# A change to a kernel

A Trainium2 kernel in raw Bass. Each change is traced through the code before it is run; then its result is given, and at the end why.

## The inputs

From the reference program:

~~~python
D_MODEL = 1024
BATCH = 1
SEQ = 512
DEPTH = 1
N_MEM = 256
A_HEADS = 4
A_HEAD_DIM = 64
A_V_DIM = 2 * A_HEAD_DIM
B_GROUPS = ((128, 1), (512, 4), (2048, 16))
B_HEADS_PER_GROUP = 4
B_HEAD_DIM = 128
C_HEADS = 4
C_HEAD_DIM = 128
N_BRANCHES = 3
BRANCH_WIDTH = 512
D_FF = -(-8 * D_MODEL // (3 * 256)) * 256
Q_BLOCK = 128
EPS = 1e-6
ALIBI_MAX_BIAS = 8.0
A_QK_COLS = A_HEADS * 2 * A_HEAD_DIM
A_V_COLS = A_HEADS * A_V_DIM
B_COLS = len(B_GROUPS) * B_HEADS_PER_GROUP * B_HEAD_DIM
C_Q_COLS = C_HEADS * C_HEAD_DIM
IN_SIZES = (A_QK_COLS, A_QK_COLS, A_V_COLS, B_COLS, B_COLS, B_COLS, C_Q_COLS)
D_IN = sum(IN_SIZES)
DEPTH_2 = 2
CHUNK = 64
D_MIX = D_MODEL
D_A = D_MIX // 2
D_B = D_MIX - D_A
HGRN_KDIM = 128
HGRN_HEADS = D_A // HGRN_KDIM
HGRN_VDIM = D_A // HGRN_HEADS
POOL_WINDOWS = (2, 4, 8, 16)
POOL_GROUPS = len(POOL_WINDOWS)
POOL_CH = D_B // POOL_GROUPS
D_IN_2 = 4 * D_A + D_B
D_FF_2 = ((8 * D_MODEL // 3) + 127) // 128 * 128
XA_HEADS = 4
def setup_inputs(seed=0):
    out = dict(first_inputs(seed))
    for name, value in second_inputs(seed + 1).items():
        if name != "x":
            out[name + "_2"] = value
    return out
def setup_inputs(seed=0):
    import zlib
    import numpy as np
    out = dict(_drawn_inputs(seed))
    spreads = {}
    factors = {'b_gate': 8.0,
     'a_q_norm': 4.396,
     'a_k_norm': 4.758,
     'a_lambda_k1': 8.0,
     'a_lambda_q2': 8.0,
     'a_subln': 4.902,
     'b_q_norm': 8.0,
     'b_k_norm': 8.0,
     'mem_norm': 8.0,
     'c_q_norm': 8.0,
     'c_k_norm': 8.0,
     'norm_ffn': 2.847,
     'xa_norm_2': 5.387,
     'mem_norm_2': 3.686,
     'ffn2_norm_2': 4.833}
    for name, (base, spread) in spreads.items():
        noise = np.random.default_rng([zlib.crc32(name.encode()), seed]).standard_normal(out[name].shape)
        drawn = base * np.exp(spread * noise) if base else spread * noise
        out[name] = __import__('jax').numpy.asarray(drawn.astype(out[name].dtype))
    for name, factor in factors.items():
        out[name] = (out[name] * factor).astype(out[name].dtype)
    return out
~~~

## The kernel

This version passes the check below. Parts that the changes do not touch are left out, as marked.

~~~python
import math
from contextlib import ExitStack
import numpy as np
import concourse.bass as bass
from concourse import mybir
P = 128
F32 = mybir.dt.float32
F32R = mybir.dt.float32r
U8 = mybir.dt.uint8
ACT = mybir.ActivationFunctionType
ALU = mybir.AluOpType
AX = mybir.AxisListType
T = 512
NT = T // P
D = 1024
DC = D // P
NM = 256
NF = 2816 // P
EPS = 1e-6
NHEAD = 4
# ... lines 21 to 26 stand in the diff
KB = 1024
def column_plan():
    plan, at = {}, 0
# ... lines 30 to 40 left out
class Schedule:
    def __init__(self):
        self.steps = []
        self.units = []
        self.njobs = 0
# ... lines 46 to 52 stand in the diff
        if kind in ("refresh", "memfresh", "hsq"):
            a["sq"] = self.nsq % SQS
            a["sq_free"] = self.sq_reader.get(a["sq"])
            self.nsq += 1
            self.sq_reader[a["sq"]] = (("hsum", a["id"]) if kind == "hsq" else
                                       ("xs" if kind == "refresh" else "ms", (a["n"], a["m"])))
        if kind in ("refresh", "memfresh") and a["m"] == 0:
# ... lines 60 to 69 stand in the diff
    def job(self, tile0, nk, /, **a):
        j = self.njobs
        self.njobs += 1
        self.step("job", j=j, tile0=tile0, nk=nk, **a)
        norms, self.norms = self.norms, []
        for kind, n in norms:
            self.step(kind, n=n)
        self.step("evac", j=j, tile0=tile0, nk=nk, **a)
        self.flush()
        return j
    def column(self, name, l, column, /, **a):
        t0 = len(self.units) * UT
        self.unit(name, l, [(k, column) for k in range(DC)])
        return self.job(t0, DC, **a)
# ... lines 84 to 89 left out
def spread(work, slots):
    state = [0, 0]
    def fill():
        state[1] += 1
        upto = len(work) * min(state[1], slots) // slots
        while state[0] < upto:
            state[0] += 1
            work[state[0] - 1]()
    return fill
def build_schedule():
    s = Schedule()
    step, column = s.step, s.column
    step("setup")
# ... lines 103 to 108 stand in the diff
        s.defer(lambda: step("hnorm", id=id, src=src, gain=gain, ones=ones, n=n, dim=dim, sq=sq))
    def vturn(**a):
        s.defer(lambda: step("vturn", **a))
    needx = {k: [("xl", (0, k))] for k in range(DC)}
    for h in range(NHEAD):
        for w, (c, g) in enumerate((("Q", "a_q_norm"), ("K", "a_k_norm"))):
            j = column("w_in", 0, 4 * w + h, rhs="x", n=T, evac="scale", dst=("A" + c, h), need=needx)
            needx = {}
            hnorm(("A" + c, h), ("A" + c, h), g, "halves", T, 64, [("evac", j)])
        j = column("w_in", 0, 8 + h, rhs="x", n=T, evac="scale", dst=("VT", h % 2), free=[("v", ("A", h - 2))] if h >= 2 else [])
        vturn(id=("A", h), src=("VT", h % 2), nt=NT, dst=("AV", h), need=("evac", j))
# ... lines 120 to 148 stand in the diff
                for m in (2 * jj, 2 * jj + 1):
                    gate_chunk(n, m, gate_dst(m))
# ... lines 151 to 156 left out
    def b_jobs(h):
        out = []
        for g in range(3):
            for w, (c, gain) in enumerate((("Q", "b_q_norm"), ("K", "b_k_norm"))):
                def go(g=g, w=w, c=c, gain=gain):
                    dst = (f"B{c}{h % 2}", g)
                    free = [("score", b_tiles[h - 2][-1]["i"])] if h >= 2 else []
# ... lines 164 to 171 left out
                      dfree=[("pv", b_tiles[h - 2][-1]["i"])] if h >= 2 else [])
            out.append(go)
        return out
    b_tiles = [[dict(kind="B", h=h, t=t, need=[("hn", (f"B{c}{g}", h)) for c in "QK" for g in range(3)],
                     need_v=[("v", ("B", h, g)) for g in range(3)]) for t in range(NT)] for h in range(NHEAD)]
    a_tiles = [dict(kind="A", h=h, t=t, need=[("hn", ("AQ", h)), ("hn", ("AK", h))], need_v=[("v", ("A", h))])
               for h in range(NHEAD) for t in range(NT)]
# ... lines 179 to 214 left out
        vturn(id=("C", h), src=("VT", h % 2), nt=NM // P, dst=("CV", h), need=("evac", j))
    gates_c = [lambda m=m: gate_chunk(2, m, ("GC", m)) for m in range(DC)]
    gates_c[0]()
    attend([dict(kind="C", h=h, t=t, need=[("hn", ("CQ", h)), ("hn", ("CK", h))], need_v=[("v", ("C", h))])
            for h in range(NHEAD) for t in range(NT)], gates_c[1:])
# ... lines 220 to 223 left out
        need = {k: [("ylo", k)] for k in range(DC)} if m == 0 else {}
# ... lines 225 to 241 left out
    for l in range(LAYERS):
# ... lines 243 to 245 left out
        needx = {k: [("xl", (norm, k))] for k in range(DC)}
# ... lines 247 to 298 left out
        rest = heads_out(0)
        first, second = memory(1 + l, 1, f"mem_norm_2_{l}"), []
        rest[0]()
        rest[1]()
        jk = []
# ... lines 304 to 322 left out
        rest = heads_out(1)
# ... lines 324 to 335 left out
        s.norms.append(("rstd", norm))
        needx, jq = {k: [("xl", (norm, k))] for k in range(DC)}, {}
        queries = []
# ... lines 339 to 353 stand in the diff
            j = column("xa_wo_2", l, m, rhs="xo", n=T, evac="resid", m=m, c=1.0, need=need)
            step("refresh", n=norm, m=m, gain=f"ffn2_norm_2_{l}", need=("evac", j))
# ... lines 356 to 375 left out
RAISES = {
# ... lines 377 to 379 left out
    "dve": ["setup", "xs", "xl", "rstd", "ms", "ml", "rstdm", "evac", "x", "hrec", "hn", "max", "nmax", "pn", "pvd",
            "olo", "y", "ylo", "fg", "fu", "fm", "fhh", "fhl", "fin", "hprep", "qkt", "lvd", "ho", "hgated",
# ... lines 382 to 393 stand in the diff
        def sig(name, key=None):
            counts.mark(name, key)
            last[engine_of[name]] = (sems[name], counts.now[name])
            return sems[name], 1
        def on(name, key=None):
            return sems[name], counts.value(name, key)
# ... lines 400 to 403 left out
        def fixed(name, shape, dt=F32):
            size = int(np.prod(shape[1:])) * (1 if dt == U8 else 4)
            t = nc.alloc_sbuf_tensor_at(name, shape, dt, offset=top[0])
            top[0] += (size + 31) // 32 * 32
            return t
# ... lines 409 to 411 left out
        X = fixed("x_res", [P, DC, T])
        xh_at = top[0]
        XH = fixed("x_hi", [P, DC, T], F32R)
        XL = fixed("x_lo", [P, DC, T], F32R)
# ... lines 416 to 419 left out
        cols = fixed("cols", [P, NCOL])
        ones = fixed("ones", [P, P])
        halves = fixed("halves", [P, P])
# ... lines 423 to 429 stand in the diff
            assert arena + kb * KB + size <= nc.sbuf_usable_end, (name, kb, size, nc.sbuf_usable_end - arena)
            return nc.alloc_sbuf_tensor_at(name, shape, dt, offset=arena + int(kb * KB))
        masks_f = area("masks_f", 0, [P, 7, P])
        AQ, AK, AV = (area(n, o, [P, NHEAD, T]) for n, o in (("a_q", 0), ("a_k", 8), ("a_v", 16)))
        AO = area("a_out", 42, [P, NHEAD, T])
        OAH, OAL = (area(n, o, [P, NHEAD, T], F32R) for n, o in (("oa_hi", 0), ("oa_lo", 8)))
        BQ = [area(f"b_q{s}", o, [P, 3, T]) for s, o in ((0, 24), (1, 0))]
# ... lines 437 to 443 stand in the diff
        OCH, OCL = (area(n, o, [P, NHEAD, T], F32R) for n, o in (("oc_hi", 0), ("oc_lo", 8)))
        GC = area("gate_c", 54, [P, DC, T])
        MRAW = area("mem_raw", 16, [P, DC, NM])
# ... lines 447 to 449 left out
        ML2 = nc.alloc_sbuf_tensor_at("mem2_lo", [P, DC, NM], F32R, offset=xh_at + 8 * KB)
        def mem_tensors(n, m):
            if n == 0:
# ... lines 453 to 458 stand in the diff
        VT = area("vt_sb", 94, [P, 2, T])
        GT = area("gate_sb", 98, [P, 2, T])
# ... lines 461 to 464 left out
        HK = area("h_k", 8, [P, 2, T])
        HS = area("h_suf", 12, [P, 2, T])
        QT, KT = (area(n, o, [P, 2, T]) for n, o in (("h_qt", 16), ("h_kt", 20)))
# ... lines 468 to 479 left out
        XQ = area("x_q", 8, [P, DC, T])
        XK = area("x_k", 0, [P, DC, NM])
        XV = area("x_v", 24, [P, DC, NM])
        XOH, XOL = (area(n, o, [P, DC, T], F32R) for n, o in (("xo_hi", 32), ("xo_lo", 48)))
# ... lines 484 to 497 left out
        LAM = small[:, 4:5]
        def lb(l, m):
            return small[:, 28 + 8 * l + m:29 + 8 * l + m]
# ... lines 501 to 507 stand in the diff
        TR = flat[:, 2 * T:4 * T]
        O = PS[:, 7, :]
        def bank(j):
            return PS[:, 4 + j % 3, :]
        def job_done(a):
# ... lines 513 to 518 stand in the diff
        block = ctx.enter_context(nc.Block())
        @block.sync
        def _(sp):
            sp.dma_start(X[:, :, :], dram["x"]).then_inc(sems["d_x"], 16)
            step = RAW * RING
            def load(i, c):
                if not (isinstance(i, int) and i * step + c < RAW):
                    sp.wait_ge(sems["unit_ready"], i * step + (c - RAW + 1))
                src = dram["weights"][bass.ds(i * step + c, 1)].rearrange("a p n -> (a p) n")
                sp.dma_start(raw[c % RAW][:, :], src).then_inc(raw_landed[c % RAW], 16)
# ... lines 529 to 539 left out
            sp.wait_ge(sems["d_out"], 16 * DC)
# ... lines 541 to 565 left out
            for c in range(NU % step):
                split(NU // step, c, c + 1 < NU % step)
# ... lines 568 to 576 stand in the diff
                return pe.matmul(out, lo, xhi, start=False, stop=stop)
            def norm_sum(kind, norm):
# ... lines 579 to 581 left out
                wait_free("O")
# ... lines 583 to 585 left out
            for kind, a in SCHEDULE.steps:
                if kind == "setup":
                    pe.wait_ge(sems["d_consts"], 96)
# ... lines 589 to 594 left out
                elif kind == "job":
# ... lines 596 to 600 left out
                    for k in range(a["nk"]):
# ... lines 602 to 611 left out
                        mm = three(out, hi, lo, xhi[:, k, 0:n], xlo[:, k, 0:n], k == 0, k == a["nk"] - 1)
                        if c == UT - 1:
                            mm.then_inc(*sig("unit_free", tile // UT))
                        elif k == a["nk"] - 1:
                            mm.then_inc(*sig("job_mid", a["j"]))
                elif kind == "hnorm":
                    pe.wait_ge(*on("hsq", a["id"]))
                    wait_free("O")
                    lhs = halves if a["ones"] == "halves" else ones
                    pe.matmul(O[:, 0:a["n"]], lhs[:, :], SQ[:, a["sq"], 0:a["n"]], start=True, stop=True)\
                        .then_inc(*sig("hsum", a["id"]))
# ... lines 623 to 667 stand in the diff
                    for key in a["need_v"]:
                        pe.wait_ge(*on(*key))
                    wait_free("O")
                    if what == "A":
                        for c in range(NT):
                            mm = pe.matmul(O, AV[:, h, c * P:(c + 1) * P], PT[:, c, :], start=(c == 0), stop=(c == NT - 1))
                    elif what == "B":
                        v = BV[h % 2]
                        pe.matmul(O, v[:, 0, 0:P], PT[:, 0, :], start=True, stop=False)
                        for g in (1, 2):
                            for c in range(NT):
                                tt = slice(c * P, (c + 1) * P)
                                pe.matmul(O[:, tt], v[:, g, tt], PT[:, 3 + g, tt], start=False, stop=False,
                                          skip_group_check=True)
                        for c in range(1, NT):
                            mm = pe.matmul(O, v[:, 0, c * P:(c + 1) * P], PT[:, c, :], start=False, stop=(c == NT - 1))
                    elif what == "C":
                        for c in range(2):
                            mm = pe.matmul(O, CV[:, h, c * P:(c + 1) * P], PT[:, c, :], start=(c == 0), stop=(c == 1))
                    else:
# ... lines 688 to 705 stand in the diff
                                c = 2 * jj + w
                                pe.wait_ge(sems["unit_ready"], i * 4 + (u0 + c + 1))
                                if not isinstance(i, int):
                                    pe.wait_ge(sems[name], i * 2 + (first + jj - 1))
                                for k in range(DC):
# ... lines 711 to 714 left out
                                    mm = three(PS[:, c, :], whi[r][:, cc], wlo[r][:, cc], XH[:, k, :], XL[:, k, :],
                                               k == 0, k == DC - 1)
                                mm.then_inc(sems["unit_free"], 1)
                                if isinstance(i, int) and jj == 0 and w == 0:
                                    norm_sum("rstd", n)
                    gate_up(0)
                    with pe.Fori(1, NF // 2) as i:
# ... lines 722 to 733 stand in the diff
                        if 1 <= li <= 7:
                            size = 1 << (li - 1)
                            for c in range(NT):
                                def second(ap):
                                    return ap.rearrange("p (b two h) -> p b two h", two=2, h=size)[:, :, 1, :]
                                mm = pe.matmul(second(out[:, o + c * P:o + (c + 1) * P]), k[:, hh, c * P:(c + 1) * P],
# ... lines 740 to 747 left out
                        for sc, t0, t1, at in pairs:
                            w = (t1 - t0) * P
# ... lines 750 to 756 stand in the diff
                    pe.wait_ge(*on("v", (l, 2 * pr + hh)))
                    wait_free("O")
# ... lines 759 to 764 left out
                    for t, group in enumerate(terms):
                        for x, (sc, w) in enumerate(group):
                            mm = pe.matmul(O[:, t * P:(t + 1) * P], v[:, sc * P:(sc + 1) * P], w, start=(x == 0),
                                           stop=(x == len(group) - 1))
                    mm.then_inc(*sig("ho_mm", (l, 2 * pr + hh)))
# ... lines 770 to 773 left out
                    pe.wait_ge(sems["d_poolw"], 16 * (l + 1))
# ... lines 775 to 778 left out
        def _(act):
            def copy(out, in_, scale=1.0):
                return act.activation(out, in_, ACT.Copy, scale=scale)
# ... lines 782 to 785 left out
            for kind, a in SCHEDULE.steps:
# ... lines 787 to 789 left out
                        act.dma_start(t[tuple([slice(None)] * len(t.shape))], dram[name]).then_inc(sems["d_consts"], 16)
# ... lines 791 to 797 left out
                        act.wait_ge(sems["d_x"], 16)
                        act.wait_ge(sems["d_consts"], 96)
# ... lines 800 to 814 left out
                                .then_inc(sems["d_mem"], 16)
                elif kind == "memfresh":
                    n, m = a["n"], a["m"]
                    act.wait_ge(sems["d_mem"], 16 * (2 * n + 1))
# ... lines 819 to 832 left out
                elif kind == "hnorm":
# ... lines 834 to 837 left out
                    act.activation(sd[:, 0:a["n"]], O[:, 0:a["n"]], ACT.Sqrt, bias=EPS,
                                   scale=1.0 / a["dim"]).then_inc(*sig("hsd", a["id"]))
                    sd_reader[0] = a["id"]
                elif kind == "vturn":
                    act.wait_ge(*on("vt", a["id"]))
                    for key in a.get("dfree", []):
                        act.wait_ge(*on(*key))
                    copy(buf(a["dst"]), TR[:, 0:a["nt"] * P]).then_inc(*sig("v", a["id"]))
                elif kind == "gate":
                    act.wait_ge(*on(*a["need"]))
# ... lines 848 to 873 stand in the diff
                    i, t, nk = a["i"], a["t"], kinds[a["kind"]]
                    act.wait_ge(*on("turned", i))
                    if t == 0 and i:
                        act.wait_ge(*on("pv", i - 1))
                    copy(PT[:, 0:nk, t * P:(t + 1) * P],
                         TR[:, 0:nk * P].rearrange("p (c q) -> p c q", c=nk)).then_inc(*sig("pt", i))
                elif kind == "pv":
                    i, h, what = a["i"], a["h"], a["kind"]
                    if what == "X":
# ... lines 883 to 889 stand in the diff
                elif kind == "split":
                    for key in a["need"]:
                        act.wait_ge(*on(*key))
                    hi = (OAH if a["dst"][0] == "OA" else MIXH)[:, a["dst"][1], :]
                    copy(hi, buf(a["src"])).then_inc(*sig("ohi", a["id"]))
                elif kind == "evac" and a["evac"] == "branch" and a["b"] == 2:
                    act.wait_ge(*on("y", (2, a["m"])))
                    copy(YH[:, a["m"], :], X[:, a["m"], :]).then_inc(*sig("yhi", a["m"]))
                elif kind == "reload":
                    act.wait_ge(*on("ylo", DC - 1))
                    act.wait_ge(*own("act"))
                    act.dma_start(X[:, :, :], dram["x"]).then_inc(sems["d_reload"], 16)
# ... lines 902 to 928 left out
        def _(dve):
            def after_own():
                if "dve" in last:
                    dve.wait_ge(*own("dve"))
# ... lines 933 to 935 left out
            for kind, a in SCHEDULE.steps:
                if kind == "setup":
                    dve.wait_ge(sems["d_consts"], 96)
# ... lines 939 to 988 left out
                elif kind == "evac":
# ... lines 990 to 997 left out
                        dve.tensor_tensor(buf(a["dst"])[:, 0:a["n"]], out, r, ALU.mult).then_inc(*sig("evac", a["j"]))
                    elif a["evac"] == "resid":
                        if a["rhs"] == "y" and m == 0:
                            dve.wait_ge(sems["d_reload"], 16)
# ... lines 1002 to 1004 left out
                        dve.tensor_tensor(FG[:, :], out, X[:, m, :], ALU.add).then_inc(*sig("evac", a["j"]))
# ... lines 1006 to 1008 left out
                    else:
# ... lines 1010 to 1013 left out
                            dve.tensor_tensor(y, out, y, ALU.mult).then_inc(*sig("evac", a["j"]))
                        else:
                            g = buf(a["gate"])
                            dve.tensor_tensor(g, out, g, ALU.mult).then_inc(*sig("evac", a["j"]))
                            after_own()
                            dve.tensor_tensor(y, y, g, ALU.add).then_inc(*sig("y", (b, m)))
# ... lines 1020 to 1023 left out
                elif kind == "hnorm":
# ... lines 1025 to 1027 left out
                    dve.wait_ge(*on("hsd", a["id"]))
                    dve.reciprocal(rec[:, 0:n], sd[:, 0:n]).then_inc(*sig("hrec", a["id"]))
                    after_own()
                    dve.scalar_tensor_tensor(buf(a["src"]), buf(a["src"]), gain_of(a["gain"]), rec[:, 0:n],
# ... lines 1032 to 1041 stand in the diff
                    n = 1
# ... lines 1043 to 1071 stand in the diff
                    else:
                        dve.tensor_scalar(p, p, rs[:, 0:1], None, ALU.mult).then_inc(*sig("pn", i))
                elif kind == "pv":
                    h, what = a["h"], a["kind"]
                    after_own()
                    if what == "A":
# ... lines 1078 to 1084 stand in the diff
                                              ALU.subtract).then_inc(*sig("olo", key))
                    else:
                        hi, lo = parts["O" + what]
                        dve.wait_ge(*on("ohi", out_key(a)))
                        dve.tensor_tensor(lo[:, h, :], O, hi[:, h, :].bitcast(F32), ALU.subtract)\
                            .then_inc(*sig("olo", out_key(a)))
                elif kind == "split":
# ... lines 1092 to 1094 left out
                    dve.wait_ge(*on("ohi", a["id"]))
                    dve.tensor_tensor(lo[:, c, :], buf(a["src"]), hi[:, c, :].bitcast(F32), ALU.subtract)\
# ... lines 1097 to 1117 left out
                        dve.tensor_tensor(FU[:, :], PS[:, 2 * jj + 1, :], RSTD[:, :], ALU.mult).then_inc(sems["fu"], 1)
                        dve.wait_ge(sems["silu"], i * 2 + (silu0 + jj + 1))
                        dve.wait_ge(sems["fu"], at("fu"))
# ... lines 1121 to 1136 left out
                elif kind == "hprep":
                    l, pr = a["l"], a["pr"]
                    after_own()
                    dve.memset(HS[:, :, :], 1.0).then_inc(*sig("hprep", (l, pr, "s")))
                    for hh in range(2):
# ... lines 1142 to 1145 left out
                        dve.tensor_scalar(HF[pr][:, hh, :], HF[pr][:, hh, :], one_minus_lb(l, h), lb(l, h),
                                          ALU.mult, ALU.add).then_inc(*sig("hprep", (l, pr) if hh else (l, pr, "f")))
                elif kind == "level":
                    l, pr, li = a["l"], a["pr"], a["li"]
# ... lines 1150 to 1167 stand in the diff
                        after_own()
                        dve.tensor_tensor(s[:, :, 0, :], s[:, :, 0, :],
                                          b[:, :, 1, size - 1:size].broadcast_to([P, nb, size]), ALU.mult)\
                            .then_inc(*sig("qkt", (l, pr, "s", li)))
                        after_own()
                        dve.tensor_tensor(b[:, :, 1, :], b[:, :, 1, :],
                                          b[:, :, 0, size - 1:size].broadcast_to([P, nb, size]), ALU.mult)\
                            .then_inc(*sig("qkt", (l, pr, "p", li)))
                    src = S if li % 2 == 0 else TR
                    tiles = src.rearrange("p (c t) -> p c t", t=P)
# ... lines 1178 to 1180 left out
                    if li == 0:
                        dve.tensor_tensor(ad, tiles, ident[:, :].rearrange("p (a t) -> p a t", a=1)
                                          .broadcast_to([P, 2 * NT, P]), ALU.mult).then_inc(*sig("lvd", (l, pr, li)))
                    elif li <= 7:
# ... lines 1185 to 1188 left out
                        dve.copy_predicated(second(ad), mask, second(tiles)).then_inc(*sig("lvd", (l, pr, li)))
                    elif li == 8:
                        dve.tensor_copy(A128[:, :, :, :].rearrange("p a c t -> p a (c t)"),
                                        src.rearrange("p (a t) -> p a t", a=2)[:, :, 0:2 * P])\
                            .then_inc(*sig("lvd", (l, pr, li)))
# ... lines 1194 to 1199 stand in the diff
                    dve.wait_ge(*on("ho_mm", (a["l"], h)))
                    dve.tensor_copy(HO[a["pr"]][:, a["hh"], :], O).then_inc(*sig("ho", (a["l"], h)))
# ... lines 1202 to 1205 left out
                    dve.tensor_tensor(HO[a["pr"]][:, a["hh"], :], HO[a["pr"]][:, a["hh"], :], HG[a["pr"]][:, a["hh"], :], ALU.mult)\
# ... lines 1207 to 1232 left out
                elif kind == "final":
                    for m in range(DC):
                        after_own()
                        dve.scalar_tensor_tensor(X[:, m, :], X[:, m, :], col("final_norm_2", m), RSTD[:, :],
                                                 ALU.mult, ALU.mult).then_inc(*sig("fin", m))
# ... lines 1238 to 1243 left out
def distance_constants():
    pos = tokens_by_residue(np.arange(T))
    dist = np.abs(pos[:, None] - pos[None, :]).astype(np.float32)
# ... lines 1247 to 1253 stand in the diff
    for h in range(NHEAD):
        g0 = np.where(dist <= 64, -slopes_b[0, h] * dist, out_of).reshape(NT, P, T).transpose(1, 0, 2)
# ... lines 1256 to 1262 stand in the diff
    masks = []
    for li in range(7):
        h = 1 << li
# ... lines 1266 to 1271 left out
    bias_a, bias_b = distance_constants()
# ... lines 1273 to 1277 left out
    for u, (name, l, tiles) in enumerate(SCHEDULE.units):
# ... lines 1279 to 1307 left out
        dram = {k: nc.dram_tensor(f"in_{k}", a.shape, mybir.dt.from_np(a.dtype), kind="ExternalInput").ap()
                for k, a in arrays.items()}
# ... lines 1310 to 1316 left out
~~~

## The check

Each version is built for the chip and then run in the instruction-level simulator with its race detector on. The run must end, and the outputs must be finite and agree with the reference within bounds. A version can fail by a data race, a semaphore race, a deadlock, NaN or inf, wrong values, a read of memory that it has not written, or a refusal by the build. The simulator fills memory that was never written with NaN and refuses most reads of bytes that still belong to an earlier tile.

## Change 1, to the kernel above

~~~diff
--- before.py
+++ after.py
@@ -21,6 +21,8 @@
 UT = 8
 RAW = 3
 SQS = 2
+BIAS_SLOTS = 4
+SPS = 4
 RING = 4
 LAMBDA_INIT = 0.8 - 0.6 * math.exp(0.0)
 LAYERS = 2
@@ -46,7 +48,6 @@
         self.nsq = 0
         self.sq_reader = {}
         self.last_sum = None
-        self.nbias = 0
         self.norms = []
         self.later = []
     def step(self, kind, /, **a):
@@ -60,10 +61,6 @@
             a["ssum_free"] = self.last_sum
         if kind in ("rstd", "rstdm"):
             self.last_sum = ("sum", (kind, a["n"]))
-        if kind == "bias":
-            self.nbias += 1
-        if kind == "score":
-            a["nbias"] = self.nbias
         self.steps.append((kind, a))
     def unit(self, name, l, tiles):
         self.units.append((name, l, tiles))
@@ -103,6 +100,8 @@
     for m in range(DC):
         step("refresh", n=0, m=m, gain="norm_mix")
     s.norms.append(("rstd", 0))
+    for i in range(BIAS_SLOTS):
+        step("bias", kind="A", i=i, h=0, t=i)
     def hnorm(id, src, gain, ones, n, dim, need):
         step("hsq", id=id, src=src, n=n, need=need)
         sq = s.steps[-1][1]["sq"]
@@ -120,29 +119,41 @@
     def gate_chunk(n, m, dst, free=()):
         j = column("w_gate", 0, 8 * n + m, rhs="x", n=T, evac="scale", dst=dst, free=list(free))
         step("gate", n=n, m=m, dst=dst, need=("evac", j))
-    i = 0
+    ntiles = 0
     def attend(tiles, work, after_pv=None):
-        nonlocal i
-        fill = spread(work, 2 * len(tiles))
+        nonlocal ntiles
+        kind = tiles[0]["kind"]
+        ahead = 1 if kind in "AB" else 2
+        before = ntiles - 1
+        fill = spread(work, 20 if kind == "X" else 2 * len(tiles))
+        def turn(a):
+            step("turn", **a)
+            fill()
+            if a["t"] == NT - 1:
+                step("pv", **a)
+                if after_pv:
+                    after_pv(a["h"])
         for k, a in enumerate(tiles):
-            a["i"] = i
-            if a["t"] == 0 and a["kind"] in "AB":
-                step("bias", kind=a["kind"], h=a["h"], after=("nmax", i - 1) if i else None)
+            a["i"] = ntiles
+            if k < SPS and before >= 0:
+                a["before"] = before
+            if k >= ahead:
+                step("probs", **tiles[k - ahead])
             step("score", **a)
+            if kind in "AB":
+                bias(ntiles + BIAS_SLOTS)
             fill()
-            if k:
-                step("turn", **tiles[k - 1])
-                fill()
-                if a["t"] == 0:
-                    step("pv", **tiles[k - 1])
-                    if after_pv:
-                        after_pv(tiles[k - 1]["h"])
-            i += 1
-        fill()
-        step("turn", **tiles[-1])
-        step("pv", **tiles[-1])
-        if after_pv:
-            after_pv(tiles[-1]["h"])
+            if k >= ahead:
+                turn(tiles[k - ahead])
+            ntiles += 1
+        for a in tiles[-ahead:]:
+            step("probs", **a)
+        for a in tiles[-ahead:]:
+            turn(a)
+    def bias(i):
+        if i < 2 * NHEAD * NT:
+            kind, rest = ("A", i) if i < NHEAD * NT else ("B", i - NHEAD * NT)
+            step("bias", kind=kind, i=i, h=rest // NT, t=rest % NT)
     def branch(n, o, gate_dst, gates_done):
         for jj in range(DC // 2):
             if not gates_done:
@@ -339,15 +350,14 @@
         for c in range(DC):
             def go(c=c):
                 nonlocal needx
-                jq[c] = column("xa_wq_2", l, c, rhs="x", n=T, evac="scale", dst=("XQ", c), need=needx)
+                column("xa_wq_2", l, c, rhs="x", n=T, evac="scale", dst=("XQ", c), need=needx)
+                jq[c] = s.njobs - 1
                 needx = {}
             queries.append(go)
         for go in queries[:4]:
             go()
-        for h in range(NHEAD):
-            attend([dict(kind="X", h=h, t=t, l=l, need=[("evac", jq[2 * h + 1]), ("evac", jk[2 * h + 1])],
-                         need_v=[("v", ("X", l, 2 * h + 1))]) for t in range(NT)],
-                   {0: queries[4:6], 1: queries[6:7], 2: queries[7:8]}.get(h, []))
+        attend([dict(kind="X", h=h, t=t, l=l, need=[("evac", jk[2 * h + 1])], queries=(jq, 2 * h + 1),
+                     need_v=[("v", ("X", l, 2 * h + 1))]) for h in range(NHEAD) for t in range(NT)], queries[4:])
         norm += 1
         for m in range(DC):
             need = {k: [("olo", ("X", l, k))] for k in range(DC)} if m == 0 else {}
@@ -382,12 +392,13 @@
             "pooled", "ptmp"],
     "pool": ["unit_hi", "unit_ready"],
 }
-DMAS = ["d_x", "d_consts", "d_bias", "d_mem", "d_reload", "d_poolw", "d_out"]
+DMAS = ["d_x", "d_consts", "d_mem", "d_reload", "d_poolw", "d_out"]
 def program(nc, dram, counts):
     ctx = ExitStack()
     with ctx:
         sems = {n: ctx.enter_context(nc.semaphore(n)) for ns in RAISES.values() for n in ns}
         sems.update({n: ctx.enter_context(nc.semaphore(n)) for n in DMAS})
+        d_bias = [ctx.enter_context(nc.semaphore(f"d_bias{k}")) for k in range(BIAS_SLOTS)]
         raw_landed = [ctx.enter_context(nc.semaphore(f"raw_landed{k}")) for k in range(RAW)]
         engine_of = {n: e for e, ns in RAISES.items() for n in ns}
         last = {}
@@ -423,7 +434,7 @@
         ident = fixed("ident", [P, P])
         masks = fixed("masks", [P, 7, P], U8)
         poolrec = fixed("poolrec", [P, 4, 16])
-        small = fixed("small", [P, 64])
+        small = fixed("small", [P, 96])
         arena = top[0]
         def area(name, kb, shape, dt=F32):
             size = int(np.prod(shape[1:])) * 4
@@ -437,7 +448,7 @@
         BK = [area(f"b_k{s}", o + 6, [P, 3, T]) for s, o in ((0, 24), (1, 0))]
         BV = [area(f"b_v{s}", o + 12, [P, 3, T]) for s, o in ((0, 24), (1, 0))]
         OBH, OBL = (area(n, o, [P, NHEAD, T], F32R) for n, o in (("ob_hi", 42), ("ob_lo", 50)))
-        BIAS = area("bias", 58, [P, NT * 768])
+        BIAS = area("bias", 58, [P, BIAS_SLOTS, 768])
         CQ = area("c_q", 24, [P, NHEAD, T])
         CK = area("c_k", 32, [P, NHEAD, NM])
         CV = area("c_v", 36, [P, NHEAD, NM])
@@ -453,6 +464,7 @@
                 return MRAW[:, m, :], MH, ML
             return MRAW2[m // 4][:, m % 4, :], MH2, ML2
         SP = area("probs", 70, [P, 2, 1024])
+        SP4 = SP[:, :, :].rearrange("p a n -> p (a n)").rearrange("p (a n) -> p a n", a=SPS)
         PT = area("probs_t", 78, [P, 6, T])
         SD = area("sd", 90, [P, T])
         REC = area("rec", 92, [P, T])
@@ -501,7 +513,8 @@
         def one_minus_lb(l, m):
             return small[:, 32 + 8 * l + m:33 + 8 * l + m]
         def pair_of(first, i):
-            return small[:, first + 2 * (i % 2):first + 2 * (i % 2) + 2]
+            return small[:, first + 2 * (i % SPS):first + 2 * (i % SPS) + 2]
+        MAX, NEG_MAX, TOTAL, RECIP = 48, 56, 64, 72
         PS = ctx.enter_context(nc.psum_tensor("ps", [P, 8, T], F32))
         flat = PS[:, :, :].rearrange("p b n -> p (b n)")
         S = flat[:, 0:2 * T]
@@ -513,6 +526,10 @@
             end = a["tile0"] + a["nk"]
             return on("unit_free", end // UT - 1) if end % UT == 0 else on("job_mid", a["j"])
         jobs = [a for k, a in SCHEDULE.steps if k == "job"]
+        def probs(a):
+            return SP[:, a["i"] % 2, :] if a["kind"] in "AB" else SP4[:, a["i"] % SPS, :]
+        def score_bank(a):
+            return ((0, 1), S) if a["kind"] in "AB" else ((a["i"] % 2,), PS[:, a["i"] % 2, 0:NM])
         kinds = {"A": 4, "B": 6, "C": 2, "X": 2}
         def out_key(a):
             return ("X", a["l"], 2 * a["h"]) if a["kind"] == "X" else (a["kind"], a["h"])
@@ -568,9 +585,9 @@
         @block.tensor
         def _(pe):
             free = {}
-            def wait_free(slot):
-                if slot in free:
-                    pe.wait_ge(*on(*free[slot]))
+            def wait_free(*slots):
+                for step in {free[slot]: 1 for slot in slots if slot in free}:
+                    pe.wait_ge(*on(*step))
             def three(out, hi, lo, xhi, xlo, start, stop):
                 pe.matmul(out, hi, xhi, start=start, stop=False)
                 pe.matmul(out, hi, xlo, start=False, stop=False)
@@ -623,45 +640,52 @@
                     free["O"] = ("hsd", a["id"])
                 elif kind == "vturn":
                     pe.wait_ge(*on(*a["need"]))
-                    wait_free("T")
+                    wait_free("T0")
                     src = buf(a["src"])
                     for t in range(a["nt"]):
                         mm = pe.transpose(TR[:, t * P:(t + 1) * P], src[:, t * P:(t + 1) * P], ident[:, :])
                     mm.then_inc(*sig("vt", a["id"]))
-                    free["T"] = ("v", a["id"])
+                    free["T0"] = ("v", a["id"])
                 elif kind == "score":
                     i, h, t, what = a["i"], a["h"], a["t"], a["kind"]
                     if t == 0:
                         for key in a["need"]:
                             pe.wait_ge(*on(*key))
-                    wait_free("S")
+                        if what == "X":
+                            jq, c = a["queries"]
+                            pe.wait_ge(*on("evac", jq[c]))
+                    slots, sc = score_bank(a)
+                    wait_free(*(f"S{b}" for b in slots))
                     tt = slice(t * P, (t + 1) * P)
                     if what == "A":
                         for c in range(2):
                             r = slice(64 * c, 64 * c + 64)
-                            mm = pe.matmul(S[:, c * T:(c + 1) * T], AQ[r, h, tt], AK[r, h, :], start=True, stop=True)
+                            mm = pe.matmul(sc[:, c * T:(c + 1) * T], AQ[r, h, tt], AK[r, h, :], start=True, stop=True)
                     elif what == "B":
                         q, k = BQ[h % 2], BK[h % 2]
-                        pe.matmul(S[:, 0:T], q[:, 0, tt], k[:, 0, :], start=True, stop=True)
+                        pe.matmul(sc[:, 0:T], q[:, 0, tt], k[:, 0, :], start=True, stop=True)
                         for g in (1, 2):
                             o = T + (g - 1) * P
-                            mm = pe.matmul(S[:, o:o + P], q[:, g, tt], k[:, g, tt], start=True, stop=True)
+                            mm = pe.matmul(sc[:, o:o + P], q[:, g, tt], k[:, g, tt], start=True, stop=True)
                     elif what == "C":
-                        mm = pe.matmul(S[:, 0:NM], CQ[:, h, tt], CK[:, h, :], start=True, stop=True)
+                        mm = pe.matmul(sc, CQ[:, h, tt], CK[:, h, :], start=True, stop=True)
                     else:
                         for c in range(2):
-                            mm = pe.matmul(S[:, 0:NM], XQ[:, 2 * h + c, tt], XK[:, 2 * h + c, :],
+                            mm = pe.matmul(sc, XQ[:, 2 * h + c, tt], XK[:, 2 * h + c, :],
                                            start=(c == 0), stop=(c == 1))
                     mm.then_inc(*sig("score", i))
-                    free["S"] = ("nmax", i) if what in "AB" else ("exp", i)
+                    for b in slots:
+                        free[f"S{b}"] = ("nmax", i) if what in "AB" else ("exp", i)
                 elif kind == "turn":
                     i = a["i"]
                     pe.wait_ge(*on("pn", i))
-                    wait_free("T")
+                    wait_free("T0", "T1") if a["kind"] == "B" else wait_free("T0")
                     for c in range(kinds[a["kind"]]):
-                        mm = pe.transpose(TR[:, c * P:(c + 1) * P], SP[:, i % 2, c * P:(c + 1) * P], ident[:, :])
+                        mm = pe.transpose(TR[:, c * P:(c + 1) * P], probs(a)[:, c * P:(c + 1) * P], ident[:, :])
                     mm.then_inc(*sig("turned", i))
-                    free["T"] = ("pt", i)
+                    free["T0"] = ("pt", i)
+                    if a["kind"] == "B":
+                        free["T1"] = ("pt", i)
                 elif kind == "pv":
                     i, h, what = a["i"], a["h"], a["kind"]
                     pe.wait_ge(*on("pt", i))
@@ -688,18 +712,17 @@
                         for c in range(2):
                             mm = pe.matmul(O, XV[:, 2 * h, c * P:(c + 1) * P], PT[:, c, :], start=(c == 0), stop=(c == 1))
                         mm.then_inc(*sig("pv", (i, 0)))
-                        wait_free("T")
+                        wait_free("T1")
                         for c in range(2):
-                            mm = pe.matmul(TR[:, 0:T], XV[:, 2 * h + 1, c * P:(c + 1) * P], PT[:, c, :],
+                            mm = pe.matmul(TR[:, T:2 * T], XV[:, 2 * h + 1, c * P:(c + 1) * P], PT[:, c, :],
                                            start=(c == 0), stop=(c == 1))
-                        free["T"] = ("olo", ("X", a["l"], 2 * h + 1))
+                        free["T1"] = ("olo", ("X", a["l"], 2 * h + 1))
                     mm.then_inc(*sig("pv", i))
                     free["O"] = ("pvd", ("A", h)) if what == "A" else ("olo", out_key(a))
                 elif kind == "ffn":
                     n, u0 = a["n"], a["unit0"]
                     fg0, fu0 = counts.value("fg", ("base", n)), counts.value("fu", ("base", n))
-                    for slot in "ST":
-                        wait_free(slot)
+                    wait_free("S0", "S1", "T0", "T1")
                     def gate_up(i):
                         for jj in range(2):
                             for w, (name, first) in enumerate((("fg", fg0), ("fu", fu0))):
@@ -722,12 +745,13 @@
                         gate_up(i)
                     for u in range(2 * NF):
                         counts.mark("unit_free", u0 + u)
-                    free["S"] = free["T"] = ("fu", ("end", n))
+                    for slot in ("S0", "S1", "T0", "T1"):
+                        free[slot] = ("fu", ("end", n))
                 elif kind == "level":
                     l, pr, li = a["l"], a["pr"], a["li"]
-                    slot, out = ("S", S) if li % 2 == 0 else ("T", TR)
+                    slots, out = (("S0", "S1"), S) if li % 2 == 0 else (("T0", "T1"), TR)
                     pe.wait_ge(*on("hprep", (l, pr)) if li == 0 else on("qkt", (l, pr, li)))
-                    wait_free(slot)
+                    wait_free(*slots)
                     q, k = (HQ[pr], HK) if li == 0 else (QT, KT)
                     for hh in range(2):
                         o = hh * T
@@ -750,7 +774,8 @@
                             mm = pe.matmul(out[:, o + at * P:o + at * P + w], k[:, hh, sc * P:(sc + 1) * P],
                                            q[:, hh, t0 * P:t1 * P], start=True, stop=True)
                     mm.then_inc(*sig("lev", (l, pr, li)))
-                    free[slot] = ("lvd", (l, pr, li))
+                    for slot in slots:
+                        free[slot] = ("lvd", (l, pr, li))
                 elif kind == "hout":
                     l, pr, hh = a["l"], a["pr"], a["hh"]
                     pe.wait_ge(*on("lvd", (l, pr, 9)))
@@ -848,26 +873,26 @@
                     act.activation(buf(a["dst"]), buf(a["dst"]), ACT.Sigmoid,
                                    bias=col("b_gate", 8 * a["n"] + a["m"])).then_inc(*sig("gate", (a["n"], a["m"])))
                 elif kind == "bias":
-                    if a["after"]:
-                        act.wait_ge(*on(*a["after"]))
-                    w = NT * (T if a["kind"] == "A" else 768)
-                    act.dma_start(BIAS[:, 0:w], dram["bias" + a["kind"]][a["h"]]).then_inc(sems["d_bias"], 16)
+                    i, w = a["i"], T if a["kind"] == "A" else 768
+                    if i >= BIAS_SLOTS:
+                        act.wait_ge(*on("nmax", i - BIAS_SLOTS))
+                    act.dma_start(BIAS[:, i % BIAS_SLOTS, 0:w], dram["bias" + a["kind"]][a["h"], :, a["t"]])\
+                        .then_inc(d_bias[i % BIAS_SLOTS], 16)
                 elif kind == "score":
                     i, what = a["i"], a["kind"]
                     act.wait_ge(*on("nmax", i))
-                    nmx, tot = pair_of(48, i), pair_of(52, i)
+                    nmx, tot = pair_of(NEG_MAX, i), pair_of(TOTAL, i)
                     if what == "A":
                         for c in range(2):
-                            p = SP[:, i % 2, c * T:(c + 1) * T]
+                            p = probs(a)[:, c * T:(c + 1) * T]
                             act.activation(p, p, ACT.Exp, bias=nmx[:, c:c + 1], accum_out=tot[:, c:c + 1])\
                                 .then_inc(*sig("exp", i))
                     elif what == "B":
-                        p = SP[:, i % 2, 0:768]
+                        p = probs(a)[:, 0:768]
                         act.activation(p, p, ACT.Exp, bias=nmx[:, 0:1], accum_out=tot[:, 0:1]).then_inc(*sig("exp", i))
                     else:
-                        if i >= 2:
-                            act.wait_ge(*on("turned", i - 2))
-                        act.activation(SP[:, i % 2, 0:NM], S[:, 0:NM], ACT.Exp, bias=nmx[:, 0:1],
+                        act.wait_ge(*on("turned", a.get("before", i - SPS)))
+                        act.activation(probs(a)[:, 0:NM], score_bank(a)[1], ACT.Exp, bias=nmx[:, 0:1],
                                        scale=1.0 if what == "C" else 256 ** -0.5,
                                        accum_out=tot[:, 0:1]).then_inc(*sig("exp", i))
                 elif kind == "turn":
@@ -883,7 +908,7 @@
                         act.wait_ge(*on("pv", (i, 0)))
                         copy(XOH[:, 2 * h, :], O).then_inc(*sig("ohi", out_key(a)))
                         act.wait_ge(*on("pv", i))
-                        copy(XOH[:, 2 * h + 1, :], TR[:, 0:T]).then_inc(*sig("ohi", ("X", a["l"], 2 * h + 1)))
+                        copy(XOH[:, 2 * h + 1, :], TR[:, T:2 * T]).then_inc(*sig("ohi", ("X", a["l"], 2 * h + 1)))
                     elif what != "A":
                         act.wait_ge(*on("pv", i))
                         copy(parts["O" + what][0][:, h, :], O).then_inc(*sig("ohi", out_key(a)))
@@ -1032,10 +1057,10 @@
                                              ALU.mult, ALU.mult).then_inc(*sig("hn", a["id"]))
                 elif kind == "score":
                     i, t, what = a["i"], a["t"], a["kind"]
-                    mx, nmx = pair_of(44, i), pair_of(48, i)
-                    after_own()
-                    if t == 0 and what in "AB":
-                        dve.wait_ge(sems["d_bias"], 16 * a["nbias"])
+                    mx, nmx = pair_of(MAX, i), pair_of(NEG_MAX, i)
+                    after_own()
+                    if what in "AB":
+                        dve.wait_ge(d_bias[i % BIAS_SLOTS], 16 * (i // BIAS_SLOTS + 1))
                     if i >= 2 and what in "AB":
                         dve.wait_ge(*on("turned", i - 2))
                     dve.wait_ge(*on("score", i))
@@ -1043,29 +1068,29 @@
                     if what == "A":
                         n = 2
                         for c in range(2):
-                            dve.tensor_tensor_reduce(SP[:, i % 2, c * T:(c + 1) * T], S[:, c * T:(c + 1) * T],
-                                                     BIAS[:, t * T:(t + 1) * T], 1.0, -1e30, ALU.add, ALU.max,
+                            dve.tensor_tensor_reduce(probs(a)[:, c * T:(c + 1) * T], S[:, c * T:(c + 1) * T],
+                                                     BIAS[:, i % BIAS_SLOTS, 0:T], 1.0, -1e30, ALU.add, ALU.max,
                                                      mx[:, c:c + 1]).then_inc(*sig("max", i))
                     elif what == "B":
-                        dve.tensor_tensor_reduce(SP[:, i % 2, 0:768], S[:, 0:768], BIAS[:, t * 768:(t + 1) * 768],
+                        dve.tensor_tensor_reduce(probs(a)[:, 0:768], S[:, 0:768], BIAS[:, i % BIAS_SLOTS, :],
                                                  1.0, -1e30, ALU.add, ALU.max, mx[:, 0:1]).then_inc(*sig("max", i))
                     else:
-                        dve.tensor_reduce(mx[:, 0:1], S[:, 0:NM], AX.X, ALU.max).then_inc(*sig("max", i))
+                        dve.tensor_reduce(mx[:, 0:1], score_bank(a)[1], AX.X, ALU.max).then_inc(*sig("max", i))
                     after_own()
                     dve.tensor_scalar(nmx[:, 0:n], mx[:, 0:n], -(256 ** -0.5) if what == "X" else -1.0, None,
                                       ALU.mult).then_inc(*sig("nmax", i))
-                elif kind == "turn":
+                elif kind == "probs":
                     i, what = a["i"], a["kind"]
-                    tot, rs = pair_of(52, i), pair_of(56, i)
+                    tot, rs = pair_of(TOTAL, i), pair_of(RECIP, i)
                     n = 2 if what == "A" else 1
                     w = kinds[what] * P
                     after_own()
                     dve.wait_ge(*on("exp", i))
                     dve.reciprocal(rs[:, 0:n], tot[:, 0:n]).then_inc(*sig("ptmp", ("r", i)))
                     after_own()
-                    p = SP[:, i % 2, 0:w]
+                    p = probs(a)[:, 0:w]
                     if what == "A":
-                        q = SP[:, i % 2, T:2 * T]
+                        q = probs(a)[:, T:2 * T]
                         dve.tensor_scalar(q, q, rs[:, 1:2], LAM, ALU.mult, ALU.mult).then_inc(*sig("ptmp", ("q", i)))
                         after_own()
                         dve.scalar_tensor_tensor(p, p, rs[:, 0:1], q, ALU.mult, ALU.subtract).then_inc(*sig("pn", i))
@@ -1078,7 +1103,7 @@
                         dve.wait_ge(*on("pv", a["i"]))
                         dve.tensor_copy(AO[:, h, :], O).then_inc(*sig("pvd", ("A", h)))
                     elif what == "X":
-                        for c, src in ((0, O), (1, TR[:, 0:T])):
+                        for c, src in ((0, O), (1, TR[:, T:2 * T])):
                             key = ("X", a["l"], 2 * h + c)
                             dve.wait_ge(*on("ohi", key))
                             dve.tensor_tensor(XOL[:, 2 * h + c, :], src, XOH[:, 2 * h + c, :].bitcast(F32),
@@ -1150,18 +1175,6 @@
                     def blocks(t, h):
                         return t[:, :, :].rearrange("p a t -> p (a t)").rearrange("p (b two h) -> p b two h", two=2, h=h)
                     q, pre, size = HQ[pr], HF[pr], 1 << max(li - 1, 0)
-                    if li == 1:
-                        after_own()
-                        dve.tensor_tensor(QT[:, :, :], q[:, :, :], pre[:, :, :], ALU.mult)\
-                            .then_inc(*sig("qkt", (l, pr, "q", li)))
-                        dve.tensor_copy(KT[:, :, :], HK[:, :, :]).then_inc(*sig("qkt", (l, pr, li)))
-                    elif li > 1:
-                        after_own()
-                        dve.wait_ge(*on("lev", (l, pr, li - 1)))
-                        dve.tensor_tensor(blocks(QT, size)[:, :, 1, :], blocks(q, size)[:, :, 1, :],
-                                          blocks(pre, size)[:, :, 1, :], ALU.mult).then_inc(*sig("qkt", (l, pr, "q", li)))
-                        dve.tensor_tensor(blocks(KT, size)[:, :, 0, :], blocks(HK, size)[:, :, 0, :],
-                                          blocks(HS, size)[:, :, 0, :], ALU.mult).then_inc(*sig("qkt", (l, pr, li)))
                     if 1 <= li < 9:
                         b, s = blocks(pre, size), blocks(HS, size)
                         nb = 2 * T // (2 * size)
@@ -1194,6 +1207,19 @@
                     else:
                         dve.tensor_copy(A256[:, :, :, :].rearrange("p a c t -> p (a c t)"), src)\
                             .then_inc(*sig("lvd", (l, pr, li)))
+                    if li == 0:
+                        after_own()
+                        dve.tensor_tensor(QT[:, :, :], q[:, :, :], pre[:, :, :], ALU.mult)\
+                            .then_inc(*sig("qkt", (l, pr, "q", 1)))
+                        dve.tensor_copy(KT[:, :, :], HK[:, :, :]).then_inc(*sig("qkt", (l, pr, 1)))
+                    elif li < 9:
+                        size = 1 << li
+                        after_own()
+                        dve.tensor_tensor(blocks(QT, size)[:, :, 1, :], blocks(q, size)[:, :, 1, :],
+                                          blocks(pre, size)[:, :, 1, :], ALU.mult)\
+                            .then_inc(*sig("qkt", (l, pr, "q", li + 1)))
+                        dve.tensor_tensor(blocks(KT, size)[:, :, 0, :], blocks(HK, size)[:, :, 0, :],
+                                          blocks(HS, size)[:, :, 0, :], ALU.mult).then_inc(*sig("qkt", (l, pr, li + 1)))
                 elif kind == "hout":
                     h = 2 * a["pr"] + a["hh"]
                     after_own()
@@ -1247,7 +1273,7 @@
     out_of = np.float32(-1e30)
     slopes_a = [2.0 ** (-8.0 * (i + 1) / NHEAD) for i in range(NHEAD)]
     slopes_b = np.exp2(-8.0 * np.arange(1, 13, dtype=np.float32) / np.float32(12)).astype(np.float32).reshape(3, NHEAD)
-    bias_a = np.stack([(-np.float32(s) * dist).reshape(NT, P, T).transpose(1, 0, 2).reshape(P, -1) for s in slopes_a])
+    bias_a = np.stack([(-np.float32(s) * dist).reshape(NT, P, T).transpose(1, 0, 2) for s in slopes_a])
     sub = np.arange(P)
     rel = np.abs(sub[:, None] - sub[None, :])
     bias_b = []
@@ -1256,7 +1282,7 @@
         g1 = np.where(rel <= 64, -slopes_b[1, h] * (4 * rel).astype(np.float32), out_of)
         g2 = np.where(rel % 4 == 0, -slopes_b[2, h] * (4 * rel).astype(np.float32), out_of)
         rest = np.broadcast_to(np.concatenate([g1, g2], 1)[:, None, :], (P, NT, 2 * P))
-        bias_b.append(np.concatenate([g0, rest], 2).reshape(P, -1))
+        bias_b.append(np.concatenate([g0, rest], 2))
     return bias_a.astype(np.float32), np.stack(bias_b).astype(np.float32)
 def constants():
     t = np.arange(P)
~~~

### Trace

1. The diff in order.
 - Constants: `BIAS_SLOTS = 4`, `SPS = 4`. `Schedule` loses `nbias`.
 - Four `bias` steps are issued after the first refreshes.
 - `attend` uses a look-ahead of 1 (A, B) or 2 (C, X), a new step `probs`, and `before`.
 - All X heads of a layer go through one `attend`; the query jobs are looked up late through `jq`.
 - `d_bias` becomes four semaphores. `small` goes from 64 to 96 columns. `BIAS` becomes [P, 4, 768].
 - `SP4` views SP as four slots of 512. `pair_of` rotates by 4 from columns 48, 56, 64, 72.
 - PSUM slots S and T split into S0, S1, T0, T1 (banks 0 to 3). X's second output moves to bank 3.
 - The DVE computes QT/KT for level li+1 at the end of level li. The host bias arrays keep the NT axis.

2. Bias data. `bias_a` is now [4, 128, 4, 512]. `bias_b` concatenates (P,4,512) with (P,4,256) on axis 2, giving [4, 128, 4, 768]. The source `[a["h"], :, a["t"]]` is [128, 512] or [128, 768], and the target `BIAS[:, i % BIAS_SLOTS, 0:w]` has the same shape. The area is 4·768·4 = 12288 bytes, the same as before.

3. Bias slots. Tiles 0 to 3 load without a wait. After score 0, `bias(4)` waits `nmax` 0 and fills slot 0. The DVE reads slot 0 in `max` 0, and `after_own()` stands before `nmax` 0, so the read has finished. Tile 4 waits `d_bias[0]` ≥ 16·(4//4+1) = 32. Tile 31 is loaded after score 27 and waits slot 3 ≥ 128, which is 8 loads of 16. Can two DMAs in flight fill one count? The Trainium skill's DMA page warns of that for a shared semaphore. Load i+4 needs `nmax` i, and the DVE reached that only after the full count of load i. One load is in flight per semaphore.

4. Does anything else use the bytes 58 to 70 KB? `GC` spans 54 to 70 KB. `gates_c[0]` writes 54 to 56 only. The others run inside C's `attend`, as DVE evacuations behind the `after_own()` that follows tile 31's `max`, and no bias load exists beyond i = 31. Among the printed areas none takes these bytes at the start; the unprinted areas cannot be judged.

5. `small`. `one_minus_lb` reaches column 32+8+3 = 43. MAX takes 48..55, NEG_MAX 56..63, TOTAL 64..71, RECIP 72..79, all below 96. May ACT rewrite TOTAL of slot i%4 while the DVE still reads tile i-4? Exp i waits `nmax` i, and the DVE finished the reciprocal of i-4 before that through `after_own`. NEG_MAX at score i comes after `probs` i-4, which waited `exp` i-4. Other columns of `small` are set up in unprinted lines.

6. A and B schedule by hand. k=0: score 0, bias 4, fill. k=1: probs 0, score 1, bias 5, fill, turn 0. k=2: probs 1, score 2, turn 1. DVE score 2 waits `turned` 0, which stands one iteration earlier. PE turn 1 waits `pn` 1, which the DVE emits before score 2. Tail: probs 15, turn 15, fill, pv. The fills number 16+16 = 32, equal to `2 * len(tiles)`, so all the work is issued. The new last fill falls before `pv`. A `vturn` there waits T0's `pt`, issued before it, and no wait points forward.

7. C by hand, tiles 32 to 47, ahead 2. Score 32 (bank 0) and score 33 (bank 1) both wait `nmax` 31. k=2: probs 32, then score 34 on bank 0, which waits `exp` 32. Exp 32 waits `nmax` 32, so the DVE's max read of bank 0 has also ended. While ACT reads bank 0 the DVE and PE use bank 1. The PSUM page makes one bank and quadrant the unit of a collision, and these are separate banks.

8. SP4 reuse. Tiles 32 to 35 wait `turned` 31 through `before`, which frees all of SP even though B used 1024-wide slots. Tile 36 waits `turned` 32; turn 32 was issued at k=2, before score 36 at k=4. Tile 47 waits `turned` 43, issued at k=13. Both `a.get` branches are met by earlier steps. An index check on the view: slot 3 covers columns 1536..2047 of 2048, and 256 are used.

9. PT across heads. Turn 35 and pv 35 come at k=5, turn 36 at k=6. ACT's t = 0 copy waits `pv` i-1. Since `pv` is issued within the same `turn(a)`, the wait cannot be circular.

10. X queries. Fills after iteration k total 2k for k ≥ 1. With four items over 20 slots, items fire at fills 5, 10, 15, 20: query 4 at k=3, 5 at k=5, 6 at k=8, 7 at k=10. Head 2 scores at k=8 and needs 5; head 3 at k=12 needs 7. Both jobs come before. The wait names only column 2h+1; column 2h is an earlier evacuation on the same semaphore. `jq` is made fresh per layer and held by reference, and `s.njobs - 1` is the column's own job provided deferred steps create no jobs; the printed ones (`hnorm`, `vturn`) do not.

11. X outputs. PE writes `TR[:, T:2 * T]`, flat columns 1536..2047, which is bank 3. It waits T1; then ACT waits `pv` i, and the DVE waits `ohi`. T1 is released by `olo` of 2h+1. Turns of C and X touch 256 columns of bank 2, A's turns and `vturn` at most 512. Only B's six blocks (768 columns) cross, and that path waits both slots.

12. Other slot users. `ffn` waits and frees all four. `level` takes pairs. A `vturn` overwriting T0's record leaves T1's record in place, so the next TR level waits both. Would an omitted handler still say `wait_free("T")`? It would silently skip its wait; those lines are left out and no printed user remains.

13. Levels. Old level li formed QT/KT with size 1 << (li-1) after the updates through li-1. New code at the end of level li uses `size = 1 << li` after update li, the same values for li+1. Level 0 writes q·pre and HK for level 1. Level 8 writes for level 9, then stops by `li < 9`.

14. May QT be overwritten while PE still reads it for level li? The explicit `lev` li-1 wait was removed. The `lvd` operation reads PSUM of level li before the new writes, so its `lev` li wait must stand in the omitted lines just above it; that wait covers this reuse too. PE level li+1 waits `qkt` (l, pr, li+1), marked at level li, so nothing is circular. `after_own()` precedes the new reads of HS and HF, and the next update begins behind the same call. Reassigning `size` comes after `second` has been used.

15. Weighing. No certain fault was found. The riskiest new access is the exp write into `SP4` at the switch from B to C, closed by `act.wait_ge(*on("turned", a.get("before", i - SPS)))`. Second is the QT/KT rewrite, resting on the `lev` wait of the same level. The remaining doubt is in unprinted slot users, areas and columns of `small`. The forecast is a pass.

Verdict before the run: it passes the check (chance of passing: 85 in 100).

### Result

The version passed the check.

## Why change 1 passed

A near version deadlocked:

~~~text
DeadlockException: Deadlock detected!
simulate(): machine quiescent with 7 timeline(s) still parked — deadlock:
  Core 0: PE waits for DVE, DVE waits for PE.
  The program has branches, so an instruction said to be still to come may never run.
  Core 0: PE is stuck at I-7540 (EventSemaphore, just before kernel.py:674): evac (Sem138) is 183 and must be >= 184. DVE I-16568 (TensorTensor, kernel.py:1023) would add 1, but comes 18 instructions after I-16538, where DVE is stuck; 92 more instructions would add to it.
[cut]
~~~

From that version to this one:

~~~diff
--- before.py
+++ after.py
@@ -126,5 +126,5 @@
         ahead = 1 if kind in "AB" else 2
         before = ntiles - 1
-        fill = spread(work, 2 * len(tiles) - (4 if kind == "X" else 0))
+        fill = spread(work, 20 if kind == "X" else 2 * len(tiles))
         def turn(a):
             step("turn", **a)
~~~

The place most easily broken is the X `attend`, which now runs 16 tiles while queries 4 to 7 are still being issued as filler. PE's score at `t == 0` does `jq, c = a["queries"]` and waits `evac` of `jq[c]`. That entry is read when the program is emitted, so it resolves even for a job scheduled later. Only the filler's pace keeps the job earlier.

Before score k (k ≥ 2) there have been 2(k-1) fills. With `20 if kind == "X"`, the four columns come at fills 5, 10, 15 and 20. Head 2 scores at k=8 after 14 fills, and column 5 came at fill 10. Head 3 scores at k=12 after 22 fills, and column 7 came at fill 20.

The near version used 32 - 4 = 28 slots, so the columns came at fills 7, 14, 21 and 28. Head 2 is just met at 14, but head 3 has 22 fills and column 7 needs 28. PE then waits for the evacuation of a job that stands later in its own stream. DVE waits for PE, likely at that score. The message shows this: `evac` is 183 and must be 184, and the add comes 18 instructions beyond DVE's stuck point. The rule, from code and message: a wait that PE itself makes may name only a job issued earlier in PE's own program order.

The trace in hindsight. The forecast was right. Step 10 decided it: its fills 5, 10, 15, 20, its iterations 3, 5, 8, 10 and its needs at k=8 and k=12 all recount correctly. Step 15 ranked the `SP4` write as riskiest and did not name the filler's pace, though step 10 had closed it. Step 14 rested on an omitted `lev` wait, step 12 on unseen slot users, and steps 4 and 5 on unseen areas and columns. The pass shows no failure from these under the simulator; it does not print the lines. It settles nothing about the chip.

To carry over. When jobs are spread as filler and a consumer looks up the job number late, count the fills issued before each consumer and check that the producing job stands earlier in the same engine's stream; the lookup itself will not reveal a job that comes too late.
